# A change to a kernel

A Trainium2 kernel in Tile. Each change is traced through the code before it is run; then its result is given, and at the end why.

## The inputs

From the reference program:

~~~python
D_MODEL = 2048
BATCH = 1
SEQ = 256
DEPTH = 1
GRID_W = 64
CTX_LEN = 256
RWKV_HEADS = 16
RWKV_HEAD_DIM = 64
RWKV_DIM = RWKV_HEADS * RWKV_HEAD_DIM
DECAY_LORA = 96
AAA_LORA = 96
GATE_LORA = 256
RWKV_COLS = 3 * RWKV_DIM + 2 * DECAY_LORA + 2 * AAA_LORA + GATE_LORA
DIFF_HEADS = 8
DIFF_QK_DIM = 64
DIFF_V_DIM = 2 * DIFF_QK_DIM
DIFF_DIM = DIFF_HEADS * DIFF_V_DIM
DIFF_QK_COLS = DIFF_HEADS * 2 * DIFF_QK_DIM
DIFF_COLS = 2 * DIFF_QK_COLS + DIFF_DIM
DIFF_SCALE = DIFF_QK_DIM ** -0.5
ROPE_THETA = 10000.0
Q_BLOCK = 128
GATE_COLS = 2 * D_MODEL
N_IN = RWKV_COLS + DIFF_COLS + GATE_COLS
N_GROUPS = 4
EXPERTS_PER_GROUP = 8
N_EXPERTS = N_GROUPS * EXPERTS_PER_GROUP
TOP_K = 2
D_EXPERT = 512
MOE_BLOCK = 128
NORM_EPS = 1e-6
SUBLN_EPS = 1e-5
LNX_EPS = 64e-5
kernel_name = "hybrid_rwkv7_diffattn_hmoe_dit"
_first_inputs = setup_inputs
_narrow_inputs = setup_inputs
~~~

The reference program's inputs, by name, type and shape:

~~~text
x: float32 [1, 256, 2048]
c: float32 [1, 2048]
ctx: float32 [1, 256, 2048]
c_ctx: float32 [2048]
ada_w: float32 [1, 2048, 12288]
ada_b: float32 [1, 12288]
norm1_g: float32 [1, 2048]
norm2_g: float32 [1, 2048]
w_in: float32 [1, 2048, 10880]
shift_mu: float32 [1, 3712]
rwkv_w0: float32 [1, 2, 1024]
rwkv_w2: float32 [1, 2, 96, 1024]
rwkv_a0: float32 [1, 2, 1024]
rwkv_a2: float32 [1, 2, 96, 1024]
rwkv_g2: float32 [1, 256, 1024]
rwkv_k_k: float32 [1, 1024]
rwkv_k_a: float32 [1, 1024]
rwkv_r_k: float32 [1, 16, 64]
rwkv_lnx_g: float32 [1, 1024]
rwkv_lnx_b: float32 [1, 1024]
qn_g: float32 [1, 64]
kn_g: float32 [1, 64]
diff_lambda: float32 [1, 4, 64]
subln_g: float32 [1, 128]
w_pa: float32 [1, 1024, 2048]
w_pb: float32 [1, 1024, 2048]
w_out: float32 [1, 2048, 2048]
router_g_w: float32 [1, 2048, 4]
router_g_b: float32 [1, 4]
router_e_w: float32 [1, 2048, 32]
router_e_b: float32 [1, 32]
exp_w1: float32 [1, 32, 2048, 512]
exp_w3: float32 [1, 32, 2048, 512]
exp_w2: float32 [1, 32, 512, 2048]
~~~

## The kernel

This version passes the check below. Parts that the changes do not touch are left out, as marked.

~~~python
import math
from contextlib import ExitStack
import numpy as np
import concourse.bass as bass
import concourse.tile as tile
from concourse import mybir
F32 = mybir.dt.float32
F32R = mybir.dt.float32r
I32 = mybir.dt.int32
AF = mybir.ActivationFunctionType
ALU = mybir.AluOpType
AX = mybir.AxisListType
PSUM = bass.MemoryType.PSUM
DRAM = bass.MemoryType.DRAM
P = 128
D = 2048
KT = 16
T = 256
TT = 512
O_DIFF = 3712
O_GATE = 6784
C = 64
H2 = (slice(0, 64), slice(64, 128))
NC = 8
E = 32
# ... lines 26 to 37 left out
PP = {}
# ... lines 39 to 43 left out
NPP = _o
# ... lines 45 to 74 left out
def rope_tables():
# ... lines 76 to 78 left out
    cs, sn = np.cos(ang), np.sin(ang)
    cs = np.stack([cs, cs], 2).reshape(T, 64)
    sn = np.stack([-sn, sn], 2).reshape(T, 64)
    t = [x.reshape(2, P, 64).transpose(1, 0, 2).reshape(P, 128) for x in (cs, sn)]
    return np.ascontiguousarray(np.concatenate(t, 1).astype(np.float32))
def pack_params(a):
# ... lines 85 to 94 left out
    o, _ = PP["mul"]
# ... lines 96 to 125 left out
    at, o = {}, 0
    for x in p:
        at[x] = o
# ... lines 129 to 152 left out
class Body:
    def __init__(self, tc, I, out, dbg=None, stop=None):
        self.tc, self.nc, self.I, self.out = tc, tc.nc, I, out
# ... lines 156 to 170 left out
    def run(self):
        nc, I = self.nc, self.I
        self.K = {}
        cp = self.pool("const")
        self.consts(cp, 0, NC0)
        self.ident = self.K["ident"]
# ... lines 177 to 194 left out
    def mixer(self, es):
        nc, I = self.nc, self.I
# ... lines 197 to 200 left out
        self.cp = self.pool("mconst", es=esm)
        self.pp = self.cp.tile([P, NPP], F32, name="pp")
# ... lines 203 to 211 left out
        with ExitStack() as es1:
# ... lines 213 to 235 left out
            with ExitStack() as es2:
                self.rw = self.pool("rw", es=es2)
                st = self.interleave(self.feats(0), 1.234)
# ... lines 239 to 251 left out
    def plan(self):
        win = "w_in"
        S = []
# ... lines 255 to 272 left out
        A = tm(1024, xc, self.dk, 3)
# ... lines 274 to 296 left out
        self.steps, self.done, self.at, self.credit, self.low = S, set(), None, 0.0, None
# ... lines 298 to 311 left out
        raw, parts, at = [], [], 0
        self.free, used = [None] * RAW0, []
        for src, split, fn, _ in self.steps:
# ... lines 315 to 350 left out
    def step(self):
# ... lines 352 to 361 left out
        self.at = None
# ... lines 363 to 382 left out
    def fm_steps(self, w, kt, col, M, names, finish, begin=None):
# ... lines 384 to 452 left out
    def after(self, m, last):
        self.tc.add_manual_dep(m.ins, last.ins.name, mybir.DependencyInfo(mybir.DependencyClass.NoSync,
                                                                          mybir.DependencyReason.DATA), reason="order")
# ... lines 456 to 484 left out
    def ada_rest(self):
        nc, I = self.nc, self.I
        steps = []
        for s in range(8):
            bank = []
            c0 = 4096 + s * 1024
            def fn(raw, k, h, bank=bank, c0=c0, s=s):
                end = k == KT - 1 and h == 1
                if k == 0 and h == 0:
                    bank.append(self.psd.tile([P, 256], F32, tag="ada", name="ada"))
                    if s < ADAV:
                        bank.append(self.sh.tile([P, 4, 256], F32, tag="ada", name="ada"))
# ... lines 497 to 503 left out
                for j in range(4 * end) if s < ADAV else (2 * h, 2 * h + 1):
                    js = slice(32 * j, 32 * j + 32)
                    if s < ADAV:
                        nc.tensor.matmul(b[js, :], self.K["ones"][:, 0:32], bank[1][:, j, :], start=True, stop=True,
                                         tile_position=(0, 32 * j))
# ... lines 509 to 512 left out
                if end:
# ... lines 514 to 518 left out
                    if s // 2 == 1:
                        pt = self.ps.tile([P, 512], F32, tag="ps", name="pt")
# ... lines 521 to 532 left out
    def ada_first(self, c, w):
        n = 1024 // w
        steps = []
        for s in range(2):
            bank = []
            def fn(raw, k0, s=s, bank=bank):
                if k0 == 0:
                    bank.append(self.ps.tile([P, 512], F32, tag="ps", name="ada")[:, 0:w])
                for k in range(k0, k0 + n):
                    j = slice(k % 4 * 32, k % 4 * 32 + 32)
                    self.nc.tensor.matmul(bank[0][j, :], self.cs[:, k, :], raw[:, k - k0, :], start=(k < 4), stop=(k >= KT - 4),
                                          tile_position=(0, j.start))
# ... lines 545 to 552 left out
    def startup(self):
        nc, I, V, cp, sp = self.nc, self.I, self.V, self.cp, self.sp
# ... lines 555 to 558 left out
        self.cs = cs = cp.tile([P, KT, 32], F32, name="cs")
# ... lines 560 to 573 left out
    def tokens(self):
        nc = self.nc
        for k in range(KT):
            pt = self.psa.tile([P, 512], F32, tag="acc", name="pt")
            for i in range(4):
                nc.tensor.transpose(pt[:, i * P:(i + 1) * P], self.xt[:, i, k * P:(k + 1) * P], self.ident)
            if k % 2:
                nc.vector.tensor_copy(self.xn[:, k, :], pt)
            else:
                nc.scalar.copy(self.xn[:, k, :], pt)
        self.free += [self.xt[:, i, j:j + 1024] for i in range(4) for j in range(0, D, 1024)]
    def modulate(self, k0, n, s, bank):
        nc, V, xn = self.nc, self.V, self.xn
        row = self.sp.tile([P, 512], F32, tag="row", name="row", bufs=2)[:, 0:n * P]
        nc.scalar.copy(row, bank)
        pt = self.ps.tile([P, 512], F32, tag="ps", name="pt")[:, 0:n * P]
        for q in range(n):
            nc.tensor.transpose(pt[:, q * P:(q + 1) * P], row[:, q * P:(q + 1) * P], self.ident)
        ks = slice(k0, k0 + n)
        m = self.ms[:, s, ks, :]
        nc.vector.tensor_reduce(m, pt.rearrange("p (q j r) -> p q r j", q=n, j=4)[:, :, 0:2, :], AX.X, ALU.add)
        bias = V["adab"][:, s * KT + k0:s * KT + k0 + n].unsqueeze(2).to_broadcast([P, n, 2])
# ... lines 596 to 599 left out
        nc.vector.tensor_tensor(m, m, V["g1"][:, ks].unsqueeze(2).to_broadcast([P, n, 2]), ALU.mult)
# ... lines 601 to 616 left out
    def merge_steps(self, f, b):
        nc = self.nc
        g = []
        def begin():
            for j in range(2):
                g.append([])
                for c in range(b, 2):
                    t = self.mp.tile([P, T], F32, tag=f"g{c}", name=f"g{c}", bufs=2)
                    nc.sync.dma_start(t, self.gate[c * KT + f + j])
                    g[j].append(t)
# ... lines 627 to 635 left out
        return self.fm_steps(("w_pa", "w_pb")[b], 8, f * P, P, "rd"[b], finish, begin)
# ... lines 637 to 639 left out
        nc, I = self.nc, self.I
# ... lines 641 to 659 left out
    def wout_steps(self):
        nc = self.nc
        S = []
        rb = [None]
        blocks = [(0, 512), (512, 512), (1024, 512), (1536, 256), (1792, 256)]
        for n, (c0, wd) in enumerate(blocks):
            ns = slice(c0, c0 + wd)
            acc, g = [], []
            kn, end = 1024 // wd * KC // 4, n == len(blocks) - 1
            def fn(k0, hi, lo, n=n, ns=ns, acc=acc, g=g, wd=wd, kn=kn, end=end):
                if k0 == 0:
                    acc.extend(self.psa.tile([P, 512], F32, tag="acc", name="acc")[:, 0:wd] for _ in range(2))
                    g.extend(self.mq.tile([P, 512], F32, tag=t, name=t)[:, 0:wd] for t in ("gt1", "sc2", "g2"))
                    for t, row in zip(g, (self.mod[0:1, ns], self.mod[2:3, ns], self.I["norm2_g"][:, ns])):
                        nc.sync.dma_start(t, row.to_broadcast([P, wd]))
# ... lines 675 to 679 left out
                for i in range(2):
                    for k in range(k0, k0 + kn):
                        mh, ml = self.mixed(k)
                        for q, (a, b) in enumerate(((mh, hi), (mh, lo), (ml, hi))):
# ... lines 684 to 686 left out
                if n and k0 in (4, 8, 12):
                    next(rb[0])
                if k0 + kn == KT:
# ... lines 690 to 699 left out
                    else:
                        rb[0] = self.router_block(*blocks[n], last=n == len(blocks) - 2)
            S += [(self.part(x), True, lambda hi, lo, k0=x[1], fn=fn: fn(k0, hi, lo), 0.65 * KC) for x in wout_parts(c0, wd)]
        return S
    def router_inputs(self):
        nc, I, mp = self.nc, self.I, self.mq
# ... lines 706 to 709 left out
        nc.sync.dma_start(brt, I["br"].unsqueeze(1))
        self.pl = self.psl.tile([P, 512], F32, tag="pl", name="pl")
        pt = self.ps.tile([P, 512], F32, tag="ps", name="pt")
        for k in range(KT):
            nc.tensor.matmul(pt[0:36, 0:1], self.wr[:, k, :], self.sh2c[:, k:k + 1], start=(k == 0), stop=(k == KT - 1))
        lc = mp.tile([36, P], F32, name="lc")
        nc.vector.tensor_scalar(lc, self.K["ones"][0:36], pt[0:36, 0:1], brt, ALU.mult, ALU.add)
        nc.tensor.transpose(pt[:, 128:164], lc, self.ident[0:36, 0:36])
        self.lcs = mp.tile([P, 36], F32, name="lcs")
        nc.vector.tensor_copy(self.lcs, pt[:, 128:164])
    def router_block(self, c0, wd, last):
        nc = self.nc
        hts = []
        for k in range(0, wd, T):
            pt = self.ps.tile([P, 512], F32, tag="ps", name="pt")
            for j in range(2):
                for i in range(2):
                    nc.tensor.transpose(pt[:, (j * 2 + i) * P:(j * 2 + i + 1) * P],
                                        self.xa[:, i, c0 + k + j * P:c0 + k + (j + 1) * P], self.ident)
            hts.append(self.mq.tile([P, 2, T], F32, tag="ht", name="ht", bufs=2))
            nc.scalar.copy(hts[-1], pt.rearrange("p (k t) -> p k t", k=2))
        yield
        for k in range(wd // P):
            kt = c0 // P + k
            nc.tensor.matmul(self.pl[0:36, 0:T], self.wr[:, kt, :], hts[k // 2][:, k % 2, :], start=(kt == 0),
                             stop=(last and k == wd // P - 1))
        yield
        if last:
            lt = self.mq.tile([36, T], F32, name="lt")
            nc.scalar.copy(lt, self.pl[0:36, 0:T])
            self.pt = self.ps.tile([P, 512], F32, tag="ps", name="pt")
            for i in range(2):
                m = nc.tensor.matmul(self.pt[:, i * 36:i * 36 + 36], lt[:, i * P:i * P + P], self.ident[0:36, 0:36], start=(i == 0),
                                     stop=False)
                if i:
                    self.after(m, prev)
                prev = m
        yield
    def router_last(self, c0, wd):
        nc = self.nc
        for i in range(2):
            pt = self.ps.tile([P, 512], F32, tag="ps", name="pt")[:, 0:wd]
            for k in range(0, wd, P):
                nc.tensor.transpose(pt[:, k:k + P], self.xa[:, i, c0 + k:c0 + k + P], self.ident)
            ht = self.mq.tile([P, 512], F32, tag="ht", name="ht", bufs=2)[:, 0:wd]
            nc.scalar.copy(ht, pt)
            for k in range(0, wd, P):
                m = nc.tensor.matmul(self.pt[:, i * 36:i * 36 + 36], ht[:, k:k + P], self.wr[:, (c0 + k) // P, :], start=False,
                                     stop=(i == 1 and k == wd - P))
            if i:
                self.after(m, prev)
            prev = m
    def router_outputs(self):
# ... lines 763 to 768 left out
        for i in range(2):
            nc.vector.scalar_tensor_tensor(self.lg[:, i], self.pt[:, i * 36:i * 36 + 36], self.rs[:, i:i + 1], self.lcs,
                                           ALU.mult, ALU.add)
    def derived(self):
        nc, V, cp = self.nc, self.V, self.cp
        self.S = {}
        def der(name, src, mul, add):
            w = PP[src][1]
            t = cp.tile([P, w], F32, name="d_" + name)
            nc.vector.tensor_scalar(t, V[src], mul, add, ALU.mult, ALU.add)
            self.S[name] = t
        for m in ("mu", "mul", "mug"):
            der(m + "_h", m, 0.5, 0.0)
            der(m + "_1", m, -1.0, 1.0)
        der("w0n", "w0", -1.0, 0.0)
        der("a0n", "a0", -1.0, 0.0)
        der("ka1", "ka", -1.0, 1.0)
# ... lines 786 to 791 stand in the diff
    def sigmoid(self, src, dst, scale=-1.0, nbias=0.0, post=None):
        nc = self.nc
        n = dst.shape[0]
        nc.scalar.activation(dst, src, AF.Exp, scale=scale, bias=nbias)
        nc.vector.tensor_scalar_min(dst, dst, 1e30)
        nc.scalar.activation(dst, dst, AF.Ln, bias=self.B["one"][:n])
        nc.scalar.activation(dst, dst, AF.Exp, scale=-1.0, bias=0.0 if post is None else post[:n])
    def rsqrt(self, src, dst, scale, eps):
        nc = self.nc
# ... lines 801 to 813 left out
    def split(self, src, hi, lo, eng=None):
        self.nc.scalar.copy(hi, src)
        (eng or self.nc.vector).tensor_tensor(lo, src, f32(hi), ALU.subtract)
    def shift(self, acc, M, mu_h, mu_1, n):
        nc = self.nc
        pad = self.sh.tile([P, n, 258], F32, tag="pad", name="pad")
        nc.gpsimd.memset(pad[:M, :n, 0:1], 0.0)
        nc.gpsimd.memset(pad[:M, :n, 257:258], 0.0)
        src = acc[:M, :n * T].rearrange("p (s t) -> p s t", s=n)
        nc.scalar.copy(pad[:M, :n, 1:257], src)
        nb = self.sh.tile([P, n, T], F32, tag="nb", name="nb")
        nc.gpsimd.tensor_tensor(nb[:M, :n, :], pad[:M, :n, 0:256], pad[:M, :n, 2:258], ALU.add)
        out = self.sh.tile([P, n, T], F32, tag="own", name="own")
        nc.scalar.activation(out[:M, :n, :], src, AF.Copy, scale=mu_1)
        nc.vector.scalar_tensor_tensor(out[:M, :n, :], nb[:M, :n, :], mu_h, out[:M, :n, :], ALU.mult, ALU.add)
        return out
    def rwkv_all(self, st):
        nc, tail = self.nc, iter(())
        for q in range(4):
            for w in self.within(st[0]):
                yield w * (0.8408 if q < 3 else 0.0)
            yield from self.braid(self.within(st[1]), tail, q)
            nxt = yield from self.deltas(st, q)
            tail = self.tail(st, q)
            st = nxt
        yield "x"
# ... lines 840 to 845 stand in the diff
    def braid(self, a, b, q):
        live = [a, b]
        while live:
            for g in list(live):
                w = next(g, None)
                if w is None:
                    live.remove(g)
                else:
                    yield w if isinstance(w, str) else w * (0.77 if q < 3 else 1.2705) * (1.0 if len(live) == 1 else 0.5)
    def feat(self, hp):
        nc, I, S, V, K = self.nc, self.I, self.S, self.V, self.K
        pst, tl = self.pst, self.rwt
        col = lambda a, i=hp: a[:, i:i + 1]
        c3 = lambda ap: ap.rearrange("p (c t) -> p c t", c=NC)
        fs = slice(hp * P, hp * P + P)
        o = hp % 2
        yield f"kvr{hp // 2}"
        t = {}
        for base, nm, n in ((8, "k", TT), (16, "v", TT), (0, "r", T)):
            t[nm] = tl(nm if n == T or nm == "k" else f"v{o}", [P, n])
            nc.sync.dma_start(t[nm], self.kvr[base + hp])
        r, k, v = t["r"], t["k"], t["v"]
        sq = tl("sq", [P, TT], tag="t1")
        nc.scalar.activation(sq, k, AF.Square, scale=col(V["kk"]))
        yield 1.5
        pk = pst("pk")
        nc.tensor.matmul(pk, K["bones"], sq, start=True, stop=True)
        yield 0.753
        kkn = tl("kkn", [P, TT])
        self.rsqrt(pk, kkn, 1.0, self.B["e12"])
# ... lines 876 to 882 stand in the diff
            lw = tl("lw", [96, TT], tag="lw")
            nc.sync.dma_start(w2, I["rwkv_w2"][0, d, :, fs])
            nc.sync.dma_start(a2, I["rwkv_a2"][0, d, :, fs])
            nc.sync.dma_start(lw, self.lora[d])
            yield 2.034
            pw = pst("pw")
            nc.tensor.matmul(pw, w2, lw, start=True, stop=True)
            yield 0.436
            la = tl("la", [96, TT], tag="lw")
# ... lines 892 to 896 left out
            self.sigmoid(pw, ld, nbias=col(S["w0n"], d * 8 + hp), post=self.B["mhalf"])
# ... lines 898 to 900 left out
            nc.vector.tensor_tensor_scan(along(cum), K["reset"], along(ld), 0.0, ALU.mult, ALU.add)
            a = tl("a", [P, TT], tag="t4")
            self.sigmoid(pa, a, nbias=col(S["a0n"], d * 8 + hp))
            yield 2.244
            cx = tl("cx", [P, NC, C + 1])
            edge = 0 if d == 0 else C
            nc.gpsimd.memset(cx[:, :, edge:edge + 1], 1.0)
            incl = cx[:, :, 1:C + 1] if d == 0 else cx[:, :, 0:C]
            excl = cx[:, :, 0:C] if d == 0 else cx[:, :, 1:C + 1]
            nc.scalar.activation(incl, c3(cum), AF.Exp, scale=-1.0)
            ic = tl("ic", [P, TT], tag="t3")
            nc.scalar.activation(ic, cum, AF.Exp)
            f = tl("f", [P, TT], tag="t5")
            nc.scalar.activation(f, a, AF.Identity, scale=col(V["ka"]), bias=col(S["ka1"]))
            yield 1.0
            if d == 0:
                nc.gpsimd.tensor_copy(fsum, f[:, T:])
            else:
# ... lines 919 to 938 stand in the diff
        yield 0.5
        pcf = pst("pcf")
        nc.tensor.matmul(pcf[:, 0:T], K["bones"], fsum, start=True, stop=True)
        nc.vector.tensor_tensor(bon, pcf[:, 0:T], v[:, T:], ALU.mult)
        st["bon"] = bon
        return st
    def within(self, st):
        nc, K = self.nc, self.K
        pst, tl = self.pst, self.rwt
        o, kq, pr = st["o"], st["kq"], st["pr"]
        st["A"] = A = self.rb.tile([P, 2, NC, 2, C], F32, tag=f"A{o}", name="A")
        st["M"] = M = self.rb.tile([P, 2, 4, 2, C], F32, tag=f"M{o}", name="M")
        if o == 0:
            self.dg16 = self.rb.tile([P, 2, 16, 32], F32, tag="s", name="diag")
        for d in range(2):
            n = "0" if d == 0 else str(1 + o)
# ... lines 955 to 961 stand in the diff
            pc = pst("pc")
            for c in range(4):
                nc.tensor.matmul(pc[:, c * P:(c + 1) * P], kq[d][:, c].rearrange("p a s -> p (a s)"), bd[:, c, :],
                                 start=True, stop=True)
            nc.vector.tensor_tensor(A[:, d, 0:4].rearrange("p c h t -> p (c h) t"), pc.rearrange("p (a t) -> p a t", t=C),
                                    mA.to_broadcast([P, 8, C]), ALU.mult)
            yield 0.5
            for c in range(4, NC, 2):
                px = pst("px")
                for i in range(2):
                    nc.tensor.matmul(px[:, i * T:(i + 1) * T].rearrange("p (a x) -> p a x", a=2),
                                     kq[d][:, c + i].rearrange("p a s -> p (a s)"), bd[:, c + i:c + i + 5:4, :],
                                     start=True, stop=True)
                p4 = px.rearrange("p (i a h t) -> p i a h t", i=2, a=2, t=C)
                m4 = [m.unsqueeze(1).to_broadcast([P, 2, 2, C]) for m in (mA, mM)]
                nc.vector.tensor_tensor(A[:, d, c:c + 2], p4[:, :, 0], m4[0], ALU.mult)
                nc.vector.tensor_tensor(M[:, d, c - 4:c - 2], p4[:, :, 1], m4[1], ALU.mult)
                yield 0.5
            for i in range(2):
                rs = self.rows(o, i)
                nc.scalar.copy(self.dg16[rs, d], A[rs, d, :, :, 32 * i:32 * i + 32].rearrange("p c h t -> p (c h) t"))
        st["kt"] = kt = self.rb.tile([P, 2 * NC, P], F32, tag=f"kt{o}", name="kt")
        for d in range(2):
            for h4 in range(2):
                pq = pst("pq")
                for c in range(4):
                    nc.tensor.transpose(pq[:, c * P:(c + 1) * P], kq[d][:, h4 * 4 + c].rearrange("p a s -> p (a s)"),
                                        self.ident)
                c0 = d * NC + h4 * 4
                nc.scalar.copy(kt[:, c0:c0 + 4, :], pq.rearrange("p (c f) -> p c f", c=4))
                yield 0.3
    def values(self, st):
        nc, pst = self.nc, self.pst
        o, v, A = st["o"], st["v"], st["A"]
        vs, us = H2[o], H2[1 - o]
        st["vu"] = vu = self.rb.tile([P, 2 * NC, P], F32, tag=f"vu{o}", name="vu")
        for h4 in range(2):
            pv = pst("pv")
            for c in range(4):
                nc.tensor.matmul(pv[vs, c * P:(c + 1) * P], v[:, (h4 * 4 + c) * C:(h4 * 4 + c + 1) * C], self.ident,
                                 start=True, stop=True, tile_position=(0, o * 64))
            for d in range(2):
                c0 = d * NC + h4 * 4
                nc.scalar.copy(vu[vs, c0:c0 + 4, :], pv[vs, :].rearrange("p (c f) -> p c f", c=4))
            yield
        for d in range(2):
            for h4 in range(2):
                pb = pst("pb")
                c0 = d * NC + h4 * 4
                for c in range(4):
                    for h in range(2):
                        nc.tensor.matmul(pb[us, c * P + h * 64:c * P + h * 64 + 64], A[vs, d, h4 * 4 + c, h, :],
                                         vu[vs, c0 + c, H2[h]], start=True, stop=True,
                                         tile_position=(o * 64, (1 - o) * 64))
# ... lines 1016 to 1024 stand in the diff
        self.low = nc.gpsimd
        for n, w in enumerate(self.inverse([s["A"] for s in st])):
            if n % 2:
                next(side, None)
            yield w * (1.0 if q < 3 else 0.731)
        for _ in side:
            pass
        self.low = None
        fe, nxt = (self.feats(q + 1) if q < 3 else iter(())), [None]
        def ahead(n):
            for _ in range(n):
                try:
                    w = next(fe)
                except StopIteration as e:
                    if e.value is not None:
                        nxt[0] = e.value
# ... lines 1041 to 1117 stand in the diff
        nc.scalar.copy(self.y, py.rearrange("p (o t) -> p o t", o=2))
        yield 0.0
        return nxt[0]
    def tail(self, st, q):
        nc, I, V, K = self.nc, self.I, self.V, self.K
        pst, tl = self.pst, self.rwt
        y = self.y
        two = lambda ap: ap.rearrange("p (o t) -> p o t", o=2)
        g2 = tl("g2", [P, 2, T], tag="t2")
# ... lines 1127 to 1130 left out
        nc.tensor.matmul(two(pm), self.bmean, y, start=True, stop=True)
        yield 0.5 if q < 3 else 0.0285
        nc.vector.tensor_tensor(y, y, two(pm), ALU.subtract)
# ... lines 1134 to 1137 left out
        nc.tensor.matmul(two(pm2), self.bmean, ysq, start=True, stop=True)
        yield 0.5
        rs = tl("rs", [P, 2, T], tag="t4")
        self.rsqrt(two(pm2), rs, 1.0, self.B["lnx"])
        yield 0.5 if q < 3 else 0.595
        nc.vector.tensor_tensor(y, y, rs, ALU.mult)
        pg = pst("pg")
        for o in range(2):
            hp = 2 * q + o
            nc.scalar.activation(y[:, o], y[:, o], AF.Identity, scale=V["lg"][:, hp:hp + 1], bias=V["lb"][:, hp:hp + 1])
            for a in range(2):
                nc.tensor.matmul(pg[:, o * T:(o + 1) * T], g2[:, a, o * P:(o + 1) * P], sxg[:, a, :],
                                 start=(a == 0), stop=(a == 1))
        yield 0.5 if q < 3 else 0.0
        for o in range(2):
            nc.vector.tensor_tensor(y[:, o], y[:, o], st[o]["bon"], ALU.add)
        yield 0.5 if q < 3 else 0.2765
        nc.vector.tensor_tensor(y, y, two(pg), ALU.mult)
# ... lines 1156 to 1163 left out
    def rows(self, o, i):
        return slice((1 - o) * 64 + 32 * i, (1 - o) * 64 + 32 * i + 32)
    def inverse(self, As):
        nc, tl, pst = self.nc, self.rwt, self.pst
        NB = 2 * NC * 2
        Av = [A.rearrange("p d c h t -> p (d c h) t") for A in As]
# ... lines 1170 to 1177 left out
        for s in range(30, -1, -1):
            n = 31 - s
            nc.vector.tensor_tensor(prod[:, :n, :n], z[:, s + 1:, s + 1:], na[:, s, s + 1:].unsqueeze(1).to_broadcast([P, n, n]),
# ... lines 1181 to 1185 left out
        Z = self.rb.tile([P, NB, 32], F32, tag="s", name="Z")
        nc.vector.transpose(Z.rearrange("p n t -> p t n"), z)
        yield 3.077
        for g in range(2):
            ph = [pst("ph") for _ in range(2)]
            for o in range(2):
                r0, r1 = rows(o, 0), rows(o, 1)
                for n in range(16):
                    m = g * 16 + n
                    nc.tensor.matmul(ph[o][r1, n * 32:n * 32 + 32], Av[o][r0, m, 32:64], ZT[r0, m, :],
                                     start=True, stop=True, tile_position=(r0.start, r1.start))
                nc.scalar.copy(H[r1, g * 16:g * 16 + 16], ph[o][r1, :].rearrange("p (n t) -> p n t", n=16))
            yield 0.7
            pz = [pst("pz") for _ in range(2)]
            for o in range(2):
                r0, r1 = rows(o, 0), rows(o, 1)
                for n in range(16):
                    m = g * 16 + n
                    nc.tensor.matmul(pz[o][r0, n * 32:n * 32 + 32], H[r1, m, :], Z[r1, m, :],
                                     start=True, stop=True, tile_position=(r1.start, r0.start))
                nc.scalar.copy(Av[o][r0, g * 16:g * 16 + 16, 32:64], pz[o][r0, :].rearrange("p (n t) -> p n t", n=16))
                nc.scalar.copy(Av[o][rows(o, g), :, 32 * g:32 * g + 32], Z[rows(o, g)])
            yield 0.7
    def pst(self, name):
        return self.ps.tile([P, 512], F32, tag="ps", name=name)
    def rwt(self, name, shape, bufs=1, tag=None):
        return self.rw.tile(shape, F32, tag=tag or name, name=name, bufs=bufs)
    def diff(self):
        nc, I, K = self.nc, self.I, self.K
        df = self.df
        pst = self.pst
        def tl(name, shape, bufs=1, tag=None):
            return df.tile(shape, F32, tag=tag or name, name=name, bufs=bufs)
        dl = tl("dl", [P, 4, 64], tag="sq")
        nc.sync.dma_start(dl, I["diff_lambda"][0].unsqueeze(0).to_broadcast([P, 4, 64]))
# ... lines 1221 to 1231 left out
        st = tl("st", [P, 4, 2, 64])
        gk = tl("gk", [P, 64])
        hab = lambda ap: ap.rearrange("p (h a b) -> p h a b", h=2, a=2)
        for i, n in enumerate(("qn_g", "kn_g")):
            gb = gk if i else tl("gq", [P, 64], tag="p1")
            nc.sync.dma_start(gb, I[n][0].unsqueeze(0).to_broadcast([P, 64]))
            for t in range(2):
                ts = slice(t * 64, t * 64 + 64)
                for m in range(2):
                    nc.gpsimd.tensor_tensor(ct[:, 2 * i + t, m, :], rope[:, 0, ts], gb, ALU.mult)
                    nc.gpsimd.tensor_tensor(hab(st[:, 2 * i + t, m, :]), hab(rope[:, 1, ts]), hab(gb)[:, :, ::-1, :], ALU.mult)
# ... lines 1243 to 1246 left out
        def prepare(h):
            g, hs = h // 2, slice((h % 2) * P, (h % 2) * P + P)
# ... lines 1249 to 1264 left out
            nc.vector.tensor_tensor(seg, seg, rs.unsqueeze(2).to_broadcast([P, 12, 64]), ALU.mult)
# ... lines 1266 to 1270 left out
            nc.gpsimd.tensor_tensor(swp(t1), swp(flat(qk[:, 0:4, :]))[:, :, ::-1, :],
                                    swp(st.rearrange("p a m d -> p (a m d)")), ALU.mult)
            nc.vector.tensor_tensor(flat(ro[:, 0:4, :]), flat(qk[:, 0:4, :]), ct.rearrange("p a m d -> p (a m d)"), ALU.mult)
            yield 0.7
            nc.gpsimd.tensor_tensor(ro[:, 4:6, :].rearrange("p a (m d) -> p (a m) d", m=2),
                                    qk[:, 4:6, :].rearrange("p a (m d) -> p (a m) d", m=2),
                                    gk.unsqueeze(1).to_broadcast([P, 4, 64]), ALU.mult)
# ... lines 1278 to 1280 left out
            for a in range(2):
                nc.tensor.transpose(pq[:, a * P:(a + 1) * P], ro[:, a, :], self.ident)
            qT = qz[h % 2]
            for m in range(2):
                nc.scalar.copy(qT[H2[m], m, :], pq[H2[m], 0:T])
            yield 0.5
            pk = pst("pk")
            for a in range(4):
                nc.tensor.transpose(pk[:, a * P:(a + 1) * P], ro[:, 2 + a, :], self.ident)
            kT = tl("kT", [P, 512], 2)
            nc.scalar.copy(kT, pk)
            return qT, kT, vt
        def attend(h, qT, kT, vt):
            oT = tl("o", [P, T])
            for t in range(2):
                ts = slice(t * P, t * P + P)
                pm, r = [], []
                for m in range(2):
# ... lines 1299 to 1309 left out
                    pm.append(p)
                    r.append(sm)
# ... lines 1312 to 1316 left out
                for k in range(4):
                    nc.tensor.transpose(pa[:, k * P:(k + 1) * P], pm[0][:, k * P:(k + 1) * P], self.ident)
                aT = tl("aT", [P, 4, P])
                nc.scalar.copy(aT, pa.rearrange("p (k q) -> p k q", k=4))
# ... lines 1321 to 1329 left out
            pn = pst("pn")
# ... lines 1331 to 1354 left out
    def route(self, lg, tl):
        nc, K = self.nc, self.K
        V = nc.vector
# ... lines 1358 to 1380 left out
            V.tensor_tensor(c[:, a, :, 8:16], c[:, a, :, 8:16], K["before"].rearrange("p (j k) -> p j k", j=8), ALU.mult)
# ... lines 1382 to 1385 left out
        S = tl("S", [P, 2, E])
# ... lines 1387 to 1391 left out
        def gates():
# ... lines 1393 to 1406 left out
            pg = tl("pg", [P, 2])
# ... lines 1408 to 1417 left out
            G = tl("G", [P, 2, E])
# ... lines 1419 to 1421 left out
    def moe(self, es):
        nc, I, K, sh2c = self.nc, self.I, self.K, self.sh2c
        mo = self.pool("mo", es=es)
        ps = self.pool("mps", 2, PSUM, es=es)
        def tl(name, shape, bufs=1, tag=None, dt=F32):
            return mo.tile(shape, dt, tag=tag or name, name=name, bufs=bufs)
        def pst(tag, bufs=2):
            return ps.tile([P, 512], F32, tag=tag, name="p" + tag, bufs=bufs)
# ... lines 1430 to 1438 left out
        R = tl("R", [P, 2, E])
        for i in range(2):
            pr = pst("t")
# ... lines 1442 to 1454 left out
        G = gates()
        self.tap("G", G)
        chunks, prev = [0], [None]
# ... lines 1458 to 1478 left out
        def gates_of(pg):
            pt = pst("t")
# ... lines 1481 to 1488 left out
        def turned(hm):
            pt = pst("t")
# ... lines 1491 to 1505 left out
        def gate_places(e0):
            pg = tl("pg", [P, 2, P], 2)
# ... lines 1508 to 1512 left out
        order = ExitStack()
        order.enter_context(self.tc.manual_schedule(engines={mybir.EngineType.PE}))
# ... lines 1515 to 1517 left out
        for pi in range(E // 2):
# ... lines 1519 to 1522 left out
            pg = gate_places(e0)
# ... lines 1524 to 1545 left out
            pt = gates_of(pg)
# ... lines 1547 to 1558 left out
            def down(w, hs, n):
                wd = hs.stop - hs.start
                o = pst("o", 4)[:, 0:wd]
                for f in range(4):
                    for e in range(2):
                        es_ = slice(e * 64, e * 64 + 64)
                        nc.tensor.matmul(o[es_, :], hT[:, f, es_], w[e][:, f, hs], start=(f == 0), stop=(f == 3),
                                         tile_position=(0, e * 64))
# ... lines 1567 to 1609 left out
        with self.tc.If(most > SLOTS):
            nc.vector.memset(acc, 0.0)
            with self.tc.For_i(0, E, 1) as e:
# ... lines 1613 to 1616 left out
                for b in range(2):
                    pe = tl("pe", [P, 2, P], 2)
                    pg = tl("pg", [P, 2, P], 2)
# ... lines 1620 to 1670 left out
~~~

## The check

Each version is built for the chip and then run in the instruction-level simulator with its race detector on. The run must end, and the outputs must be finite and agree with the reference within bounds. A version can fail by a data race, a semaphore race, a deadlock, NaN or inf, wrong values, a read of memory that it has not written, or a refusal by the build. The simulator fills memory that was never written with NaN and refuses most reads of bytes that still belong to an earlier tile. Tile gives a tile its slot at its first write; tiles of one tag take their slots in the order in which the code first writes them, while other ready work may be reordered; a deadlock over slots is found when the kernel is built.

## Change 1, to the kernel above

~~~diff
--- before.py
+++ after.py
@@ -786,6 +786,8 @@
         der("sg8", "sg", 0.8, 0.0)
         self.zb = cp.tile([1, TT], mybir.dt.bfloat16, name="zb")
         nc.vector.memset(self.zb, 0.0)
+        self.eye2 = cp.tile([P, C], F32, name="eye2")
+        nc.vector.tensor_tensor(self.eye2, self.ident[:, 0:C], self.ident[:, C:], ALU.add)
         t = cp.tile([P, P], F32, name="bmean")
         nc.vector.tensor_scalar_mul(t, self.K["bones"], 1.0 / 64)
         self.bmean = t
@@ -840,6 +842,7 @@
         yield from tail
     def feats(self, q):
         self.ce = self.rwt("ce", [P, 2, 2, NC], 2)
+        self.pts = [self.rwt(f"P{d}", [P, NC, 2, C]) for d in range(2)]
         a = yield from self.feat(2 * q)
         b = yield from self.feat(2 * q + 1)
         return a, b
@@ -876,7 +879,7 @@
         nc.vector.scalar_tensor_tensor(kkn, k, col(V["kk"]), kkn, ALU.mult, ALU.mult)
         yield 1.0
         fsum = bon = tl("bon", [P, T], 2, tag=f"bon{o}")
-        st = dict(hp=hp, o=o, v=v, kq=[], pr=[], ce=self.ce)
+        st = dict(hp=hp, o=o, v=v, kq=[], pr=[self.pts[d][:, :, 1 - o, :] for d in range(2)], r=[], ce=self.ce)
         for d in range(2):
             w2 = tl("w2", [96, P])
             a2 = tl("a2", [96, P])
@@ -919,20 +922,20 @@
                 nc.gpsimd.tensor_tensor(fsum, fsum, f[:, T:], ALU.add)
             nc.gpsimd.tensor_tensor(f, f, k, ALU.mult)
             kqd = tl(f"kq{d}", [P, NC, 2, C], tag=f"b{2 * o + d}")
-            prd = tl(f"pr{d}", [P, NC + 4, C], 2, tag=f"pr{2 * o + d}")
+            rd = tl(f"R{d}", [P, 4, C], 2, tag=f"R{2 * o + d}")
             step = 1 - 2 * d
             nc.vector.tensor_tensor(a, a, kkn, ALU.mult)
             yield 0.0
-            nc.vector.tensor_tensor(prd[:, 0:NC, ::step], c3(kkn), excl, ALU.mult)
+            nc.vector.tensor_tensor(st["pr"][d][:, :, ::step], c3(kkn), excl, ALU.mult)
             yield 0.5
             nc.vector.scalar_tensor_tensor(kqd[:, :, 1 - o, ::step], c3(a), -1.0, c3(ic), ALU.mult, ALU.mult)
             yield 0.023
             nc.vector.tensor_tensor(kqd[:, :, o, :], c3(f), c3(ic), ALU.mult)
-            nc.vector.tensor_tensor(prd[:, NC:, :], r.rearrange("p (c t) -> p c t", c=4), incl[:, 4:, :], ALU.mult)
+            nc.vector.tensor_tensor(rd, r.rearrange("p (c t) -> p c t", c=4), incl[:, 4:, :], ALU.mult)
             end = cx[:, :, C if d == 0 else 0].rearrange("p (a b) -> p a b", a=2)
             nc.gpsimd.tensor_copy(self.ce[:, o, d].rearrange("p (a b) -> p a b", a=2), end if d == 0 else end[:, :, ::-1])
             st["kq"].append(kqd)
-            st["pr"].append(prd)
+            st["r"].append(rd)
             yield 0.5
         nc.gpsimd.tensor_tensor(fsum, fsum, k[:, T:], ALU.mult)
         nc.vector.scalar_tensor_tensor(fsum, r, col(V["rk"]), fsum, ALU.mult, ALU.mult)
@@ -955,7 +958,8 @@
             bd = self.rb.tile([P, 2 * NC, P], F32, tag=f"vu{d}", name="bd")
             for h in range(2):
                 nc.gpsimd.memset(bd[H2[h], 0:NC + 4, H2[1 - h]], 0.0)
-                nc.scalar.copy(bd[H2[h], 0:NC + 4, H2[h]], pr[d][H2[h]])
+                nc.scalar.copy(bd[H2[h], 0:NC, H2[h]], pr[d][H2[h]])
+                nc.scalar.copy(bd[H2[h], NC:NC + 4, H2[h]], st["r"][d][H2[h]])
             mA = K["mA" + n].unsqueeze(1)
             mM = K["mM" + n].unsqueeze(1)
             yield 1.5
@@ -1016,9 +1020,17 @@
                 nc.scalar.copy(vu[us, c0:c0 + 4, :], pb[us, :].rearrange("p (c f) -> p c f", c=4))
                 yield
     def deltas(self, st, q):
-        nc, K = self.nc, self.K
+        nc, K, pt = self.nc, self.K, self.pts
         pst, tl, ident = self.pst, self.rwt, self.ident
+        FW, FG, FC, FO = (0.1, 0.1, 0.1, 0.1) if q < 3 else (0.7, 0.7, 0.7, 0.7)
+        W = self.rb.tile([P, 2 * NC, P], F32, tag="W", name="W")
         def side():
+            for dc in range(0, 2 * NC, 4):
+                pp = pst("pp")
+                for c in range(4):
+                    nc.tensor.transpose(pp[:, c * P:(c + 1) * P], pt[dc // NC][:, dc % NC + c].rearrange("p o t -> p (o t)"), ident)
+                nc.scalar.copy(W[:, dc:dc + 4, :], pp.rearrange("p (c f) -> p c f", c=4))
+                yield
             for s in st:
                 yield from self.values(s)
         side = side()
@@ -1041,77 +1053,114 @@
                     return
                 if isinstance(w, str):
                     yield w
+        for dc in range(0, 2 * NC, 4):
+            d, c0 = dc // NC, dc % NC
+            pw = pst("pW")
+            for c in range(4):
+                for h in range(2):
+                    for s in st:
+                        us = H2[1 - s["o"]]
+                        nc.tensor.matmul(pw[us, c * P + h * 64:c * P + h * 64 + 64], s["A"][us, d, c0 + c, h, :],
+                                         W[us, dc + c, H2[h]], start=True, stop=True)
+            (nc.vector.tensor_copy if dc % NC else nc.scalar.copy)(W[:, dc:dc + 4, :], pw.rearrange("p (c f) -> p c f", c=4))
+            for s in st:
+                us = H2[1 - s["o"]]
+                pu = pst("pu")
+                for c in range(4):
+                    for h in range(2):
+                        nc.tensor.matmul(pu[us, c * P + h * 64:c * P + h * 64 + 64], s["A"][us, d, c0 + c, h, :],
+                                         s["vu"][us, dc + c, H2[h]], start=True, stop=True)
+                (nc.scalar.copy if s["o"] else nc.vector.tensor_copy)(
+                    s["vu"][us, dc:dc + 4, :], pu[us].rearrange("p (c f) -> p c f", c=4))
+            yield from ahead(2)
+            yield FW
+        order = [(i, 3 - i if i < 4 else 11 - i) for i in range(NC)]
+        G = self.rb.tile([P, 6, 2, 2, C], F32, tag="A1", name="G")
+        for i in range(0, 6, 2):
+            pg = pst("pG")
+            for j in range(2):
+                for d, c in enumerate(order[i + j + 1]):
+                    for h in range(2):
+                        for s in st:
+                            o, us = s["o"], H2[1 - s["o"]]
+                            n = ((j * 2 + o) * 2 + d) * C
+                            nc.tensor.matmul(pg[H2[h], n:n + C], W[us, d * NC + c, H2[h]], s["kt"][us, d * NC + c, H2[h]],
+                                             start=True, stop=True, tile_position=(us.start, h * 64))
+            nc.vector.tensor_tensor(G[:, i:i + 2].rearrange("p i o d c -> p (i o d) c"), pg.rearrange("p (a c) -> p a c", a=8),
+                                    self.eye2.unsqueeze(1).to_broadcast([P, 8, C]), ALU.add)
+            yield from ahead(2)
+            yield FG
+        state = self.rb.tile([P, 4, 2, 2, C], F32, tag="s", name="state")
+        ce = st[0]["ce"]
+        def added(i):
+            p = pst("pS")
+            for h in range(2):
+                prev = None
+                for s in st:
+                    for d, c in enumerate(order[i]):
+                        n = (2 * s["o"] + d) * C
+                        m = nc.tensor.matmul(p[H2[h], n:n + C], s["kt"][:, d * NC + c, H2[h]], s["vu"][:, d * NC + c, H2[h]],
+                                             start=(prev is None), stop=(i == 0 and n == 3 * C), tile_position=(0, h * 64))
+                        if prev is not None:
+                            self.after(m, prev)
+                        prev = m
+            return p
         py = self.psx.tile([P, 512], F32, tag="py", name="py")
         nc.tensor.matmul(py, self.zb[:, 0:P], self.zb, start=True, stop=False)
-        state = self.rb.tile([P, 2, 2, 2, C], F32, tag="s", name="state")
-        ce = st[0]["ce"]
-        for i in range(NC):
-            cs = (i, 3 - i if i < 4 else 11 - i)
-            so, sn = (state[:, (i + e) % 2] for e in range(2))
-            two = slice(cs[0], NC + cs[1] + 1, NC + cs[1] - cs[0])
-            if i:
-                pb = [pst("pb") for _ in range(2)]
-                for s in st:
-                    o, us = s["o"], H2[1 - s["o"]]
-                    for d, c in enumerate(cs):
-                        m = nc.tensor.matmul(pb[1 - o][us, d * C:(d + 1) * C], ident[us, us], s["vu"][us, d * NC + c, H2[1 - o]],
-                                             start=(d == 0), stop=False)
-                        if d:
-                            self.after(m, prev)
-                        prev = m
-                    for h in (1 - o, o):
-                        for d, c in enumerate(cs):
-                            m = nc.tensor.matmul(pb[h][us, d * C:(d + 1) * C], s["pr"][d][H2[h], c, :], so[H2[h], o, d, :],
-                                                 start=(h == o), stop=(h == o or d == 1), tile_position=(h * 64, (1 - o) * 64))
-                            if h != o:
-                                self.after(m, prev)
-                                prev = m
-                for s in st:
-                    o, us = s["o"], H2[1 - s["o"]]
-                    p = [t[us, 0:2 * C].rearrange("p (d f) -> p d f", d=2) for t in pb]
-                    u = [s["vu"][us, two, H2[h]] for h in range(2)]
-                    nc.scalar.copy(u[1 - o], p[1 - o])
-                    nc.vector.tensor_tensor(u[o], u[o], p[o], ALU.add)
-                yield from ahead(2)
-                yield 0.0162 if q < 3 else 0.0168
-            pu = []
+        def free(i):
             for s in st:
                 o, us = s["o"], H2[1 - s["o"]]
-                p = pst("pu")
-                for d, c in enumerate(cs):
+                for d, c in enumerate(order[i]):
                     for h in range(2):
-                        nc.tensor.matmul(p[us, d * P + h * 64:d * P + h * 64 + 64], s["A"][us, d, c, h, :],
-                                         s["vu"][us, d * NC + c, H2[h]], start=True, stop=True)
-                pu.append(p)
-            for s, p in zip(st, pu):
-                us = H2[1 - s["o"]]
-                (nc.scalar.copy if s["o"] else nc.vector.tensor_copy)(
-                    s["vu"][us, two, :], p[us, 0:T].rearrange("p (d f) -> p d f", d=2))
-            yield from ahead(2)
-            yield 0.0056 if q < 3 else 0.3457
-            if i < NC - 1:
-                p = pst("pS")
-                for s in st:
-                    for d, c in enumerate(cs):
-                        for h in range(2):
-                            n = (2 * s["o"] + d) * C
-                            nc.tensor.matmul(p[H2[h], n:n + C], s["kt"][:, d * NC + c, H2[h]], s["vu"][:, d * NC + c, H2[h]],
-                                             start=True, stop=True, tile_position=(0, h * 64))
-                p = p[:, 0:4 * C].rearrange("p (o d v) -> p o d v", o=2, d=2)
-                if i:
-                    nc.vector.tensor_tensor(sn, p, so, ALU.add)
-                nc.vector.tensor_tensor(sn, sn if i else p, ce[:, :, :, i:i + 1].to_broadcast([P, 2, 2, C]), ALU.mult)
-            if i >= 4:
-                for s in st:
-                    for d, c in enumerate(cs):
-                        t0 = s["o"] * T + (c - 4) * C
-                        for h in range(2):
-                            nc.tensor.matmul(py[H2[h], t0:t0 + C], so[H2[h], s["o"], d, :], s["pr"][d][H2[h], c + 4, :],
-                                             start=False, stop=False, tile_position=(h * 64, h * 64))
-                            nc.tensor.matmul(py[H2[h], t0:t0 + C], s["vu"][:, d * NC + c, H2[h]], s["M"][:, d, c - 4, h, :],
-                                             start=False, stop=False, tile_position=(0, h * 64))
-            yield from ahead(2)
-            yield 0.0216 if q < 3 else 0.6
+                        nc.tensor.matmul(py[H2[h], o * T + (c - 4) * C:o * T + (c - 3) * C], s["vu"][:, d * NC + c, H2[h]],
+                                         s["M"][:, d, c - 4, h, :], start=False, stop=False, tile_position=(0, h * 64))
+        def reff(d):
+            pr = pst("pR")
+            for c in range(4):
+                for h in range(2):
+                    for s in st:
+                        o, us = s["o"], H2[1 - s["o"]]
+                        n = (c * 2 + o) * C
+                        nc.tensor.matmul(pr[H2[h], n:n + C], W[us, d * NC + 4 + c, H2[h]], s["M"][us, d, c, h, :],
+                                         start=True, stop=True, tile_position=(us.start, h * 64))
+            for s in st:
+                r = s["r"][d]
+                nc.vector.tensor_tensor(r, r, pr.rearrange("p (c o t) -> p o c t", c=4, o=2)[:, s["o"]], ALU.add)
+        p = added(0)
+        for i in range(NC - 1):
+            pn = added(i + 1) if i < NC - 2 else None
+            sn = state[:, (i + 1) % 4]
+            if i:
+                so = state[:, i % 4]
+                for h in range(2):
+                    prev = None
+                    for s in st:
+                        o = s["o"]
+                        for d in range(2):
+                            n = (2 * o + d) * C
+                            m = nc.tensor.matmul(p[H2[h], n:n + C], G[H2[h], i - 1, o, d, :], so[H2[h], o, d, :],
+                                                 start=False, stop=(n == 3 * C), tile_position=(h * 64, h * 64))
+                            if prev is not None:
+                                self.after(m, prev)
+                            prev = m
+            nc.vector.tensor_tensor(sn, p[:, 0:4 * C].rearrange("p (o d v) -> p o d v", o=2, d=2),
+                                    ce[:, :, :, i:i + 1].to_broadcast([P, 2, 2, C]), ALU.mult)
+            p = pn
+            if i < 2:
+                reff(i)
+            elif i < 6:
+                free(i + 2)
+            yield from ahead(4)
+            yield FC
+        for i in range(4, NC):
+            for s in st:
+                o = s["o"]
+                for d, c in enumerate(order[i]):
+                    for h in range(2):
+                        nc.tensor.matmul(py[H2[h], o * T + (c - 4) * C:o * T + (c - 3) * C], state[H2[h], i % 4, o, d, :],
+                                         s["r"][d][H2[h], c - 4, :], start=False, stop=False, tile_position=(h * 64, h * 64))
+            yield from ahead(4)
+            yield FO
         nc.tensor.matmul(py, self.zb[:, 0:P], self.zb, start=False, stop=True)
         yield from ahead(100)
         self.y = tl("y", [P, 2, T], tag="t1")
~~~

### Trace

1. The hunks in diff order.
 - `derived`: adds `eye2` [128, 64] as the sum of both halves of `ident`.
 - `feats`: adds tiles `P0`/`P1` [128, 8, 2, 64], one slot each, held in `self.pts`.
 - `feat`: `pr` becomes views of those tiles. The `prd` tiles of 12 blocks give way to the `R` tiles of 4 blocks.
 - `within`: the copy into `bd` splits into 8 + 4 blocks.
 - `deltas`: adds `W` [128, 16, 128] and its transposes in `side`, the products pW and pu, `G` under tag `A1`, and `state` with four slots. It also adds `added`, `free`, `reff`, and a new recurrence and output loop. The per-chunk pb/pu chain is removed.

2. Who writes P, and into which half? `feat` writes `st["pr"][d][:, :, ::step]`, a view at index 1-o. For o=0 this is index 1, and for o=1 index 0. The transpose of `pt[d][:, c]` viewed as `(o t)` puts index 0 on rows 0-63 and index 1 on rows 64-127. The reader uses `us = H2[1 - s["o"]]`, rows 64-127 for o=0. The halves agree, and both feats have written before `deltas` starts. `self.ident` is a 128×128 identity by its use in transposes.

3. Does `feats(q+1)` overwrite P while `deltas` still needs it? The generator binds `pt = self.pts` before any `ahead`. The readers are `within`'s copies and `side`'s transposes. The loop `for _ in side: pass` drains the latter before `fe` is advanced. The single slot is therefore released by reads that precede the next write, and `pt` keeps the old name. `R` has two slots for the overlap across q.

4. The split `bd` copy: blocks 0:8 from `pr`, 8:12 from `r`, together the former `0:NC + 4`. `bd[:, c + i:c + i + 5:4]` at c=4 takes blocks 4 and 8, at c+i=7 blocks 7 and 11. All are written.

5. Algebra of the new form. The old step solved u = inv(vu + PᵀS), then S' = ce(ktᵀvu + S). Now W = inv·Pᵀ and vu = inv·vu, so S' = ce(ktᵀvu + (I + ktᵀW)S). The G product has lhsT W [t, f] and rhs kt [t, c], giving Wᵀkt [f, c]. Adding `eye2`, which has the identity on both partition halves, gives the transposed operator that lhsT needs. `reff` gives r + WᵀM, which matches. The values are consistent.

6. Indices of the recurrence. `order` is (0,3),(1,2),(2,1),(3,0),(4,7),(5,6),(6,5),(7,4). G slot i holds order[i+1] for i=0..5, and steps 1..6 read `G[i - 1]`. Trip 0: p=added(0), its last matmul per h at n=192 stops, and state 1 is written. Trip 3: state 3 is read and slot 0 written. Trip 6: pn is None, p is added(6), and slot 3 is written. The output loop reads `i % 4` for 4..7, that is slots 0..3, holding states 4..7. None is overwritten early.

7. Accumulation flags in `added`: for h=0 the first matmul has start, clearing the bits of quadrants 0-1. The next three find clear bits in their own columns and overwrite. `self.after` keeps them behind the first. h=1 does the same in quadrants 2-3. The G products later have start=False and add where the bits are set. The sums are right.

8. Tags. `G` takes 1536 floats in `A1`, whose A has 2048. A's last readers are the pW and pu products, all ahead of G's first write in code. `state` takes 1024 floats in tag `s`, as Z does (32×32). Is space at risk? Per partition, 24 KiB of `pr` goes, and 8 KiB of R, 8 KiB of P, 8 KiB of W and 256 bytes of `eye2` come: growth is 256 bytes. The pool totals are not printed.

9. Operand rules: the `G` add has one PSUM input, as does the `reff` add. No gpsimd instruction gains a PSUM operand. The pu copies read only the rows `us` that were written. `pw` is written on both halves over 512 columns, and `pg` and `pr` also over 8×64 columns on both halves.

10. PSUM slots: pn is held across `ahead(4)`, beside short-lived tiles. The number of slots of `self.ps` is left out, so no cycle can be shown.

11. Row tiles. Which row and column tiles write each bank? The Trainium skill's PSUM page says two TensorE writes from different row tiles of one tiling mode into one bank × quadrant raise PSUM_COLLISION, or give silently wrong sums at 1-2 columns. Queue order is no protection, as such tiles run concurrently. In the removed code, `pb[h]` took only position (h*64, ...), and the identity product into `pb[1 - o]` used rows us, that is (1-o)*64. Each bank had one row tile. The old `pu` used a separate tile per s, and `inverse` uses separate `ph[o]` and `pz[o]`.

12. Now `pg = pst("pG")`, one bank for both s. At i=0, j=0, d=0, c=1, h=0: s=0 has us=64:128, position `(us.start, h * 64)` = (64, 0), output `pg[0:64, 0:64]`. The next matmul is s=1, us=0:64, position (0, 0), output `pg[0:64, 128:192]`. Same bank, same quadrants 0 and 1, different row tiles of the 64×64 mode, 64 fp32 columns each. Does anything stand between them? They are adjacent on TensorE, both start=True, with no `self.after`. Even that helper gives only a NoSync edge, an issue order. The Tile framework gives two TensorE instructions queue order only, which is not enough across row tiles. Disjoint columns do not help, since the hazard goes by bank × quadrant. Nothing closes this one.

13. Is this a single pair? No. It recurs for h=1 in quadrants 2 and 3, for every d and j, and in the three pG banks. `reff` repeats it: c=0, h=0, s=0 at (64, 0) into `pr[0:64, 0:64]`, then s=1 at (0, 0) into `pr[0:64, 64:128]`.

14. The pW product is milder: operands and output sit on the same half, so s=0 is tile (64, 64) and s=1 is tile (0, 0), sharing a bank but not a quadrant. The skill quotes the vendor against different row tiles in one bank at once, while its measured collision is per bank × quadrant. This is a possible earlier conflict of the same class. In `py`, the old code already placed (0, 0) and (64, 64) products, separated by full-height products. The new final loop puts them next to each other.

15. Weighing: addressing, algebra, tile lifetimes and flags hold. The pG pair is unordered across row tiles on every q, and pR repeats it. The values would be right if the writes were serial, so the expected failure is the bank conflict between matmuls, met at pG or already at pW. The remaining doubt is whether the simulator's detector reports two TensorE writers. The separate banks for `pb`, `pu`, `ph` and `pz` in the passing code suggest that it does.

Verdict before the run: it fails with a data race (chance of passing: 14 in 100).

### Result

The version failed with a data race.

~~~text
PsumBankConflict: PSUM bank conflict (core 0): PE WRITE(pG_9819) and the earlier PE WRITE(pG_9819) both use PSUM bank 4, partitions 0-31, and nothing orders them: the earlier instruction is PE instruction #5568 and engine PE is only synchronized with PE instructions through #5545. PSUM collision: two Tensor Engine matmuls from different row tiles (stationary operands at SBUF partitions 64 and 0, tiling mode 64x64) write the same PSUM bank quadrant (partitions 0-63 and 0-63) without ordering. The PE array runs different row tiles of one tiling mode concurrently; on trn2 this is NRT error 1004 (PSUM_COLLISION) at 4 or more fp32 columns per matmul and silently wrong sums at 1-2 columns.
Prior Instruction I-9820 :  PE Matmult wait:S[DVE_49]>=952 out=[dt.float32@pG_9819_set:[[512, 64], [1, 64]]] in=[dt.float32@kt_8897_set+131200:[[2048, 64], [1, 64]], dt.float32@W_9039_set+131200:[[2048, 64], [1, 64]]] start_tensor_calc=True stop_tensor_calc=True tile_size=(64, 64) tile_position=(64, 0) 
Current Instruction I-9821 :  PE Matmult out=[dt.float32@pG_9819_set+128:[[512, 64], [1, 64]]] in=[dt.float32@kt_9002_set+128:[[2048, 64], [1, 64]], dt.float32@W_9039_set+128:[[2048, 64], [1, 64]]] start_tensor_calc=True stop_tensor_calc=True tile_size=(64, 64) tile_position=(0, 0) 
~~~

## Trying a fix

Steps 12 and 13 found it: I-9820 has row tile 64 (s=0) and I-9821 row tile 0 (s=1), both writing partitions 0-63 of the one `pG` bank, unordered. A repair must give each `s` its own tile, in `reff`'s `pR` too; `pW` shares no quadrant, so it stays.

~~~diff
--- before.py
+++ after.py
@@ -1078,15 +1078,15 @@
         G = self.rb.tile([P, 6, 2, 2, C], F32, tag="A1", name="G")
         for i in range(0, 6, 2):
-            pg = pst("pG")
-            for j in range(2):
-                for d, c in enumerate(order[i + j + 1]):
-                    for h in range(2):
-                        for s in st:
-                            o, us = s["o"], H2[1 - s["o"]]
-                            n = ((j * 2 + o) * 2 + d) * C
+            for s in st:
+                o, us = s["o"], H2[1 - s["o"]]
+                pg = pst("pG")
+                for j in range(2):
+                    for d, c in enumerate(order[i + j + 1]):
+                        for h in range(2):
+                            n = (j * 2 + d) * C
                             nc.tensor.matmul(pg[H2[h], n:n + C], W[us, d * NC + c, H2[h]], s["kt"][us, d * NC + c, H2[h]],
                                              start=True, stop=True, tile_position=(us.start, h * 64))
-            nc.vector.tensor_tensor(G[:, i:i + 2].rearrange("p i o d c -> p (i o d) c"), pg.rearrange("p (a c) -> p a c", a=8),
-                                    self.eye2.unsqueeze(1).to_broadcast([P, 8, C]), ALU.add)
+                nc.vector.tensor_tensor(G[:, i:i + 2, o], pg[:, 0:4 * C].rearrange("p (i d c) -> p i d c", i=2, d=2),
+                                        self.eye2.unsqueeze(1).unsqueeze(1).to_broadcast([P, 2, 2, C]), ALU.add)
             yield from ahead(2)
             yield FG
@@ -1116,15 +1116,14 @@
                                          s["M"][:, d, c - 4, h, :], start=False, stop=False, tile_position=(0, h * 64))
         def reff(d):
-            pr = pst("pR")
-            for c in range(4):
-                for h in range(2):
-                    for s in st:
-                        o, us = s["o"], H2[1 - s["o"]]
-                        n = (c * 2 + o) * C
+            for s in st:
+                us = H2[1 - s["o"]]
+                pr = pst("pR")
+                for c in range(4):
+                    for h in range(2):
+                        n = c * C
                         nc.tensor.matmul(pr[H2[h], n:n + C], W[us, d * NC + 4 + c, H2[h]], s["M"][us, d, c, h, :],
                                          start=True, stop=True, tile_position=(us.start, h * 64))
-            for s in st:
                 r = s["r"][d]
-                nc.vector.tensor_tensor(r, r, pr.rearrange("p (c o t) -> p o c t", c=4, o=2)[:, s["o"]], ALU.add)
+                nc.vector.tensor_tensor(r, r, pr[:, 0:4 * C].rearrange("p (c t) -> p c t", c=4), ALU.add)
         p = added(0)
         for i in range(NC - 1):
~~~

Each `pG` and `pR` bank now takes matmuls from one row tile only, and the next user of its slot waits for the vector read. Each tile is read before the next `s` writes its own, so no extra tile has to stay live, and SBUF does not grow. In `p` and `py` the 64-row products put row tile `h * 64` only into its own half. Remaining risks are the four-dimensional broadcast and faults that the first one hid, wrong values included. Chance of passing: 77 in 100.

The patched version passed the check.

The run confirms the build, the race check and the values with both places mended; it was not run on a chip, and neither the `pG` nor the `pR` hunk was tested alone. The patch cures the fault. "Each tile is read before the next `s` writes its own" holds for the order of the code only, since another slot may be written sooner. "A repair must give each `s` its own tile" is too strong: a wait that orders the writes of the two row tiles would also remove the conflict. The patch gives up the alternation of both `s`, and takes six smaller `G` adds in place of three.

## Why change 1 failed

The deciding rule is in the PSUM page of the Trainium skill: two row tiles of one tiling mode may not write the same bank × quadrant unordered, whichever columns they take. A chip would be harmed: at 64 fp32 columns per matmul the page gives error 1004. Before the change, `pb[h]` kept each bank to one row tile, and the old `pu` was a separate tile for each `s`.

The trace in hindsight. The forecast of a data race was right. Step 12 decided it, by naming the exact pair that the message reports. Step 8's sum recounts to 256 bytes of growth: 24 KiB out, 24 KiB plus `eye2` in. Step 13's second place, `pR`, was never reached in the failing version and is mended in the patched version. What step 14 doubted, `pW` and the final `py` loop, stands unchanged in the patched version, so the checker accepts different row tiles in different quadrants of one bank; the chip was not run. Step 10 rested on the left-out slot count; that count is still not shown, but the patched version builds. Step 15's doubt, whether two TensorE writers are reported, is settled by the message.

To carry over. When a change packs small matmuls of several heads into one PSUM tile, list each matmul's row start and output quadrant: writes from different row tiles of one tiling mode into one bank × quadrant conflict unless something beyond queue order puts one after the other, even at disjoint columns.
